# A change to a kernel

A Trainium2 kernel in Tile. Each change is traced through the code before it is run; then its result is given, and at the end why.

## The inputs

From the reference program:

~~~python
D_MODEL = 1024
BATCH = 1
SEQ = 512
DEPTH = 1
MEM_LEN = 256
POOL_WIDTH = D_MODEL // 2
POOL_WINDOWS = (2, 4, 8, 16)
POOL_GROUPS = len(POOL_WINDOWS)
POOL_GROUP_WIDTH = POOL_WIDTH // POOL_GROUPS
DIFF_HEADS = 4
DIFF_HEAD_DIM = 64
DIFF_V_DIM = 2 * DIFF_HEAD_DIM
Q_WIDTH = DIFF_HEADS * 2 * DIFF_HEAD_DIM
ATTN_WIDTH = DIFF_HEADS * DIFF_V_DIM
MIX_WIDTH = POOL_WIDTH + ATTN_WIDTH
IN_PROJ_WIDTH = POOL_WIDTH + 2 * Q_WIDTH + ATTN_WIDTH + MIX_WIDTH
Q_BLOCK = 128
ROPE_THETA = 10000.0
CROSS_HEADS = 4
CROSS_HEAD_DIM = D_MODEL // CROSS_HEADS
D_FF = 4 * D_MODEL
NORM_EPS = 1e-6
NEG_BIG = -1e30
kernel_name = "hybrid_pool_diffattn_gated_block"
_drawn_inputs = setup_inputs
def setup_inputs(seed: int = 0) -> dict:
    key = jax.random.key(seed)
    ks = jax.random.split(key, 24)
    f32 = jnp.float32
    def nrm(k, shape, scale):
        return jax.random.normal(k, shape, f32) * scale
    def gain(k, shape):
        return 1.0 + 0.02 * jax.random.normal(k, shape, f32)
    L = DEPTH
    return {
        "x": jax.random.normal(ks[0], (BATCH, SEQ, D_MODEL), f32),
        "mem": jax.random.normal(ks[1], (BATCH, MEM_LEN, D_MODEL), f32),
        "g_mix": gain(ks[2], (L, D_MODEL)),
        "w_in": nrm(ks[3], (L, D_MODEL, IN_PROJ_WIDTH), D_MODEL ** -0.5),
        "w_pool": nrm(ks[4], (L, POOL_GROUPS, POOL_GROUP_WIDTH, POOL_GROUP_WIDTH), POOL_GROUP_WIDTH ** -0.5),
        "pool_scale": gain(ks[5], (L, POOL_WIDTH)),
        "lambda_q1": nrm(ks[6], (L, DIFF_HEAD_DIM), 0.1),
        "lambda_k1": nrm(ks[7], (L, DIFF_HEAD_DIM), 0.1),
        "lambda_q2": nrm(ks[8], (L, DIFF_HEAD_DIM), 0.1),
        "lambda_k2": nrm(ks[9], (L, DIFF_HEAD_DIM), 0.1),
        "g_subln": gain(ks[10], (L, DIFF_V_DIM)),
        "w_out": nrm(ks[11], (L, MIX_WIDTH, D_MODEL), MIX_WIDTH ** -0.5),
        "g_cross": gain(ks[12], (L, D_MODEL)),
        "g_mem": gain(ks[13], (L, D_MODEL)),
        "w_cq": nrm(ks[14], (L, D_MODEL, D_MODEL), D_MODEL ** -0.5),
        "w_ckv": nrm(ks[15], (L, D_MODEL, 2 * D_MODEL), D_MODEL ** -0.5),
        "w_co": nrm(ks[16], (L, D_MODEL, D_MODEL), D_MODEL ** -0.5),
        "g_mlp": gain(ks[17], (L, D_MODEL)),
        "w_up": nrm(ks[18], (L, D_MODEL, D_FF), D_MODEL ** -0.5),
        "w_down": nrm(ks[19], (L, D_FF, D_MODEL), D_FF ** -0.5),
        "g_final": gain(ks[20], (D_MODEL,)),
    }
def setup_inputs(seed=0):
    import zlib
    import numpy as np
    out = dict(_drawn_inputs(seed))
    spreads = {}
    factors = {'g_mix': 4.334,
     'pool_scale': 8.0,
     'lambda_q1': 6.903,
     'lambda_k2': 8.0,
     'g_subln': 24.222,
     'g_cross': 8.0,
     'g_mem': 8.0,
     'g_mlp': 12.853,
     'g_final': 8.795}
    for name, (base, spread) in spreads.items():
        noise = np.random.default_rng([zlib.crc32(name.encode()), seed]).standard_normal(out[name].shape)
        drawn = base * np.exp(spread * noise) if base else spread * noise
        out[name] = jnp.asarray(drawn.astype(out[name].dtype))
    for name, factor in factors.items():
        out[name] = (out[name] * factor).astype(out[name].dtype)
    return out
~~~

## The kernel

This version passes the check below.

~~~python
import heapq
import math
from contextlib import ExitStack, nullcontext
import numpy as np
import concourse.bass as bass
import concourse.tile as tile
from concourse import mybir
from concourse._compat import with_exitstack
F32 = mybir.dt.float32
F32R = mybir.dt.float32r
AF = mybir.ActivationFunctionType
ALU = mybir.AluOpType
AX = mybir.AxisListType
P = 128
T = 512
D = 1024
KC = D // P
NT = T // P
M = 256
MT = M // P
FF = 4096
NG = FF // (P * KC)
H = 4
EPS = 1e-6
LAM_INIT = 0.8 - 0.6 * math.exp(-0.3 * 0)
WINDOWS = (2, 4, 8, 16)
PAD = 16
START, SPACE, SOFTMAX, ATTEND, FINISH, POOLING = 20, 6, 15, 3, 6, 23
MEMIN, EARLY, LATE = 16, [4, 5, 6, 0, 1], [2, 7, 3]
WARM = 8
ON_POOL = (1, 3, 5, 7), (1, 3, 5)
STAT1, STATM, TURN = 16, 20, 5
RIGHT_START, RIGHT_SPACE = 12, 10
CO_ORDER = 0, 4, 1, 5, 2, 6, 3, 7
PARTS = "A11", "A12", "A21", "A22"
ORDER = "A11", "A12", "s1", "s2", "s3", "A22", "s4"
FIRST_ORDER = "A11", "s1", "A12", "s2", "s3", "A22", "s4"
PLAN = "k0 q0 q1 k1 q2 q3 g4 k2 g5 g6 k3 g7 u0 u1 u2 u3 g0 g1 g2 g3"
G_MIX, G_CROSS, G_MEM, G_MLP, PSCALE, GSUB, LAMS = 0, 8, 16, 24, 32, 36, 37
NG_COL = LAMS
NVEC = 4 * 64
COS, SIN, MASK, RCNT = 0, 512, 1024, 1536
NCST = RCNT + 4 * PAD
@with_exitstack
def block_kernel(ctx: ExitStack, tc: tile.TileContext, x0g, xT, memT, wv, wm, wst, wcq, wdn, wckv, wpool, vecs, csts, idn, gfin, out):
    nc = tc.nc
    ctx.enter_context(tc.manual_schedule(engines={mybir.EngineType.PE}))
    pool = ctx.enter_context(tc.tile_pool(name="sb", bufs=1))
    early = ExitStack()
    apool = early.enter_context(tc.tile_pool(name="early", bufs=1))
    mid, late = {}, {}
    psum = ctx.enter_context(tc.tile_pool(name="ps", bufs=1, space=bass.MemoryType.PSUM))
    nc.scalar.add_instruction(
        mybir.InstLoadActFuncSet(
            name=nc.get_next_instruction_name(), act_func_set_id=6, ins=[], outs=[],
            engine=mybir.EngineType.Activation,
        )
    )
    uid = [0]
    def nm(s):
        uid[0] += 1
        return f"{s}_{uid[0]}"
    EARLY_TAGS = ("at", "gate", "padu", "pad", "cst")
    LATE_TAGS = ("mraw", "mhl", "sums", "few")
    MID_TAGS = ("mfac", "mraw")
    def sb(tag, shape, bufs, dt=F32):
        if tag in MID_TAGS and not late:
            return mid["pool"].tile(shape, dt, tag=tag, name=nm(tag), bufs=bufs)
        p = apool if tag in EARLY_TAGS else late["pool"] if tag in LATE_TAGS else pool
        return p.tile(shape, dt, tag=tag, name=nm(tag), bufs=bufs)
    def tmp(dt=F32):
        return sb("tmp", [P, T], 10, dt)
    def small(n=1):
        return sb("small", [P, 4], 24)[:, :n]
    def pair(tag, bufs):
        return sb(tag, [P, 2, T], bufs, F32R)
    def ps(tag, bufs):
        return psum.tile([P, T], F32, tag=tag, name=nm(tag), bufs=bufs)
    def acc():
        return ps("acc", 2)
    def f(ap):
        return ap.bitcast(F32)
    V = nc.vector
    G = nc.gpsimd
    WPOOL = ()
    ROPE_E, MERGE_E, MLO_E, ZLO_E = G, G, G, G
    S = nc.scalar
    def mm3(o, lh, ll, rh, rl, start, stop):
        nc.tensor.matmul(o, lh, rh, start=start, stop=False)
        nc.tensor.matmul(o, lh, rl, start=False, stop=False)
        nc.tensor.matmul(o, ll, rh, start=False, stop=stop)
    def split(hi, lo, src, eng=V):
        S.copy(hi, src)
        eng.tensor_tensor(lo, src, f(hi), op=ALU.subtract)
    home = sb("vx", [P, 608], 1)
    vx = home[:, :NG_COL + T]
    vec = vx[:, :NG_COL]
    cst = sb("cst", [P, NCST], 1)
    nc.sync.dma_start(vx, x0g)
    cos_r = cst[:, COS:COS + T]
    sin_r = cst[:, SIN:SIN + T]
    mask = cst[:, MASK:MASK + T]
    ident = sb("ident", [P, P], 1)
    idle = tmp(mybir.dt.bfloat16)
    V.memset(idle, 0.0)
    warm = ps("acc", 2)
    for j in range(WARM):
        nc.tensor.matmul(warm, idle[:, :P], idle, start=j == 0, stop=j == WARM - 1)
    eps = home[:, 560:561]
    V.memset(eps, EPS)
    one_f = sb("onef", [P, P], 1)
    V.memset(one_f, 1.0)
    ones = sb("ones", [P, P], 1, F32R)
    V.tensor_copy(ones, one_f)
    blocks = []
    def add(src):
        blocks.append(src)
        return len(blocks) - 1
    raw, ready = {}, {}
    def fetch(key, src, tag, bufs):
        if key not in raw:
            raw[key] = sb(tag, [P, D], bufs)
            nc.sync.dma_start(raw[key], src)
        return raw[key]
    def part(key, name):
        return (wcq if key[0] == "cq" else wst)[4 * key[1] + PARTS.index(name)]
    def load(i):
        if i >= len(blocks):
            return
        key = blocks[i]
        if isinstance(key, tuple):
            name, n = key[2], 3 if key[0] == "cq" else 5
            if name in ("s1", "s3"):
                first, then = ("A22", "A21") if name == "s1" else ("A21", "A11")
                if key not in raw:
                    r = fetch(key, part(key, first), "mraw", n)
                    nc.gpsimd.dma_start(r, part(key, then), accum_op=ALU.add)
            elif name in PARTS:
                fetch(key, part(key, name), "mraw" if name == "A11" else "wraw", n if name == "A11" else 3)
        elif i < 2 and i not in raw:
            r = raw[i] = sb("wraw", [P, D], 3)
            nc.sync.dma_start(r[:, :T], blocks[i][:, :T])
            load_x(2 * i + 1)
            nc.sync.dma_start(r[:, T:], blocks[i][:, T:])
        else:
            fetch(i, blocks[i], "wraw", 3)
    def combined(key):
        if key[2] in ("s2", "s4"):
            r = raw[key[:2] + ("s1",)]
            V.tensor_tensor(r, r, raw[key[:2] + ("A11" if key[2] == "s2" else "A12",)], op=ALU.add)
            return r
        return raw[key]
    def prep(i):
        if i >= len(blocks) or i in ready:
            return
        load(i)
        r = combined(blocks[i]) if isinstance(blocks[i], tuple) else raw[i]
        if i in SPARE:
            hi, lo = (sb("mix", [P, 2, T], 8, F32R).rearrange("p a t -> p (a t)") for _ in range(2))
        elif i >= FIRST_UP and (i - FIRST_UP + 4) % 5 > 2:
            hi = sb("mhl", [P, D], 4, F32R)
            lo = sb("mhl", [P, D], 4, F32R)
        else:
            hi = sb("whi", [P, D], 3, F32R)
            lo = sb("wlo", [P, D], 3, F32R)
        if i == 0:
            V.tensor_copy(hi[:, :T], r[:, :T])
            V.tensor_tensor(lo[:, :T], r[:, :T], f(hi[:, :T]), op=ALU.subtract)
            split(hi[:, T:], lo[:, T:], r[:, T:])
        elif i == 1:
            for c in (slice(T), slice(T, D)):
                split(hi[:, c], lo[:, c], r[:, c])
        else:
            split(hi, lo, r, G if i in WPOOL else V)
        ready[i] = (hi, lo)
    def weights(i):
        far = 4 if i >= FIRST_UP else 0
        for j in range(i, i + 4 + far):
            if j < FIRST_CQ or (mid if j < FIRST_UP else late):
                load(j)
        for j in range(i, i + 3 + far // 2):
            if j < FIRST_CQ or (mid if j < FIRST_UP else late):
                prep(j)
        return ready.pop(i)
    def rsqrt(dst, ssum, scale, v, l, by=None):
        V.tensor_scalar(v, ssum, scale, EPS, op0=ALU.mult, op1=ALU.add)
        S.activation(l, ssum, AF.Ln, bias=eps, scale=scale)
        S.activation(dst, l, AF.Exp, scale=-0.5)
        S.activation(l, dst, AF.Square)
        V.scalar_tensor_tensor(l, l, -0.5, v, op0=ALU.mult, op1=ALU.mult)
        if by is not None:
            by(dst)
        V.scalar_tensor_tensor(dst, l, 1.5, dst, op0=ALU.add, op1=ALU.mult)
    def split_sq(sq, w, eng=V):
        hi = tmp(F32R)[:, :w]
        lo = tmp(F32R)[:, :w]
        split(hi, lo, sq, eng)
        return hi, lo
    def bcast_sum(o, hi, lo):
        nc.tensor.matmul(o, ones, hi, start=True, stop=False)
        nc.tensor.matmul(o, ones, lo, start=False, stop=True)
    def rstd_full(sp, scratch, w=T):
        o = ps("tr", 2)[:, :w]
        bcast_sum(o, *sp)
        r = sb("rstd", [P, w], 1) if w == T else sb("mrstd", [P, w + 48], 1)[:, :w]
        rsqrt(r, o, 1.0 / D, scratch, tmp()[:, :w])
        return r
    def rstd_rows(sp, n):
        hi, lo = sp
        o = ps("tr", 2)
        for i in range(n):
            c = slice(i * P, (i + 1) * P)
            nc.tensor.matmul(o[:, 2 * i:2 * i + 2], hi[:, c], ones[:, :2], start=True, stop=False)
            nc.tensor.matmul(o[:, 2 * i:2 * i + 2], lo[:, c], ones[:, :2], start=False, stop=True)
        r = sb("rrow", [P, 16], 2)[:, :2 * n]
        rsqrt(r, o[:, :2 * n], 1.0 / D, sb("rscr", [P, 8], 4)[:, :2 * n], sb("rscr", [P, 8], 4)[:, :2 * n])
        return r
    def accumulate(ss, k, src, w=T):
        if k == 0:
            S.activation(ss, src, AF.Square)
        else:
            sq = tmp()[:, :w]
            S.activation(sq, src, AF.Square)
            V.tensor_tensor(ss, ss, sq, op=ALU.add)
    def scaled(hi, lo, src, g):
        S.activation(hi, src, AF.Copy, scale=g)
        V.scalar_tensor_tensor(lo, src, g, f(hi), op0=ALU.mult, op1=ALU.subtract)
    clock = [0]
    due = []
    def after(steps, fn, *args):
        heapq.heappush(due, (clock[0] + steps, uid[0], fn, args))
        uid[0] += 1
    def run_due():
        while due and due[0][0] <= clock[0]:
            _, _, fn, args = heapq.heappop(due)
            fn(*args)
    def tick(n=1):
        for _ in range(n):
            clock[0] += 1
            run_due()
    def flush():
        while due:
            clock[0] = max(clock[0], due[0][0])
            run_due()
    def tile_mm(o, w, rhs, ks=range(KC), first=True, last=True):
        ks = list(ks)
        for n, k in enumerate(ks):
            c = slice(k * P, (k + 1) * P)
            mm3(o, w[0][:, c], w[1][:, c], rhs[k][0], rhs[k][1],
                first and n == 0, last and n == len(ks) - 1)
            tick()
    WU, WQ, WK, WGATE, WOUT, WCO = 0, 4, 8, 12, 20, 28
    base = {"u": WU, "q": WQ, "k": WK, "g": WGATE}
    plan = [(e[0], int(e[1])) for e in
            PLAN.split()]
    where = {}
    for k in range(4):
        where["v", k] = add(wv[k])
    for kind, m in plan:
        where[kind, m] = add(wm[base[kind] + m])
    for m in range(KC):
        where["out", m] = add(wm[WOUT + m])
    for m in range(KC):
        where["mk", m] = add(wckv[m])
    for half in range(2):
        for k in range(4):
            where["mv", half, k] = add(wckv[KC + 4 * half + k])
    FIRST_CQ = len(blocks)
    for n in range(2):
        for name in ORDER:
            where["cq", n, name] = add(("cq", n, name))
    for m in CO_ORDER:
        where["co", m] = add(wm[WCO + m])
    FIRST_UP = len(blocks)
    for g in range(NG):
        for n in (2 * g, 2 * g + 1):
            for name in FIRST_ORDER if n == 0 else ORDER:
                where["up", n, name] = add(("up", n, name))
        for m in range(KC):
            where["dn", g, m] = add(wdn[KC * g + m])
    SPARE = [where["dn", NG - 1, m] for m in (4, 6, 7)]
    def W(*key):
        return weights(where[key])
    xr = {0: vx[:, NG_COL:]}
    xg = {}
    ss = sb("ss", [P, T], 1)
    st = {}
    def load_x(k):
        xr[k] = tmp()
        nc.sync.dma_start(xr[k], xT[:, k, :])
    def x_in(k):
        pr = pair("xg", 8)
        scaled(pr[:, 0, :], pr[:, 1, :], xr[k], vec[:, G_MIX + k:G_MIX + k + 1])
        xg[k] = (pr[:, 0, :], pr[:, 1, :])
    load(0)
    x_in(0)
    prep(0)
    x_in(1)
    load_x(2)
    load(1)
    for k in range(4, KC):
        load_x(k)
        if k % 2:
            load(k // 2)
    nc.sync.dma_start(cst, csts)
    nc.sync.dma_start(ident, idn)
    def lambdas():
        lvec = tmp()[:, :NVEC]
        nc.gpsimd.dma_start(lvec, vecs)
        few = sb("lam", [P, 16], 1)
        lam, lsum, gsub = few[:, :4], few[:, 4:8], few[:, 8:9]
        for j in range(2):
            b = 128 * j
            V.tensor_tensor(lvec[:, b:b + 64], lvec[:, b:b + 64], lvec[:, b + 64:b + 128], op=ALU.mult)
            V.tensor_reduce(lsum[:, j:j + 1], lvec[:, b:b + 64], axis=AX.X, op=ALU.add)
            S.activation(lam[:, j:j + 1], lsum[:, j:j + 1], AF.Exp)
        V.tensor_tensor(lam[:, 2:3], lam[:, 0:1], lam[:, 1:2], op=ALU.subtract)
        V.tensor_scalar(lam[:, 3:4], lam[:, 2:3], LAM_INIT, None, op0=ALU.add)
        V.tensor_scalar(gsub, vec[:, GSUB:GSUB + 1], 1.0 - LAM_INIT, None, op0=ALU.mult)
        st["lam"], st["gsub"] = lam[:, 3:4], gsub
    def v_proj():
        o = [ps("sc", 3), ps("sc", 3), ps("sc", 3), ps("av", 1)]
        tbs = [slice(i * P, (i + 1) * P) for i in range(NT)]
        for b in range(4):
            wh, wl = W("v", b)
            for kk in range(2):
                k = 2 * b + kk
                if k not in xg:
                    x_in(k)
                c = slice(kk * T, (kk + 1) * T)
                for i, tb in enumerate(tbs):
                    nc.tensor.matmul(o[i], xg[k][0][:, tb], wh[:, c], start=k == 0, stop=False)
                for i, tb in enumerate(tbs):
                    nc.tensor.matmul(o[i], xg[k][1][:, tb], wh[:, c], start=False, stop=False)
                for i, tb in enumerate(tbs):
                    nc.tensor.matmul(o[i], xg[k][0][:, tb], wl[:, c], start=False, stop=k == KC - 1)
                accumulate(ss, k, xr[k])
        sp = split_sq(ss, T)
        def stats():
            r = rstd_full(sp, ss)
            st["rstd"] = r
            rr = rstd_rows(sp, NT)
            V.tensor_tensor(cos_r, cos_r, r, op=ALU.mult)
            V.tensor_tensor(sin_r, sin_r, r, op=ALU.mult)
            vs = []
            for i in range(NT):
                vh = sb("vr", [P, T], 8, F32R)
                vl = sb("vr", [P, T], 8, F32R)
                scaled(vh, vl, o[i], rr[:, 2 * i:2 * i + 1])
                vs.append((vh, vl))
            st["v"] = vs
            lambdas()
        after(3, stats)
    def qk_proj(which, h):
        o = acc()
        tile_mm(o, W(which, h), xg)
        a, b = tmp(), tmp()
        for j in range(4):
            S.copy(b[32 * (j ^ 1):32 * (j ^ 1) + 32, :], o[32 * j:32 * j + 32, :])
        V.tensor_tensor(a, o, cos_r, op=ALU.mult)
        ROPE_E.tensor_tensor(b, b, sin_r, op=ALU.mult)
        nc.gpsimd.tensor_tensor(a, a, b, op=ALU.add)
        s = pair("s", 6)
        top, bot = slice(0, 64), slice(64, 128)
        S.copy(s[top, 0, :], a[top, :])
        V.tensor_tensor(s[bot, 0, :], a[top, :], f(s[top, 0, :]), op=ALU.subtract)
        S.copy(s[bot, 1, :], a[bot, :])
        V.tensor_tensor(s[top, 1, :], a[bot, :], f(s[bot, 1, :]), op=ALU.subtract)
        st[which, h] = s
        if which == "k":
            z = pair("s", 6)
            nc.sync.dma_start(f(z[top, :, :]), f(s[bot, :, :]))
            nc.sync.dma_start(f(z[bot, :, :]), f(s[top, :, :]))
            st["z", h] = z
    def scores(h, i):
        q, k, z = st["q", h], st["k", h], st["z", h]
        n = P * (i + 1)
        tb = slice(i * P, (i + 1) * P)
        es, sm = [], small(2)
        for c in range(2):
            o = ps("sc", 3)
            nc.tensor.matmul(o[:, :n], q[:, c, tb], k[:, c, :n], start=True, stop=False)
            nc.tensor.matmul(o[:, :n], q[:, c, tb], z[:, c, :n], start=False, stop=True)
            e, mn = tmp(), small()
            with tc.high_priority():
                V.tensor_tensor_reduce(e[:, :n], o[:, :n], mask[:, T - n:], -0.125, 3.0e38,
                                       ALU.add, ALU.min, mn)
                S.activation(e[:, :n], e[:, :n], AF.Exp, bias=mn, scale=-1.0, accum_out=sm[:, c:c + 1])
            es.append(e)
        V.reciprocal(sm, sm)
        V.tensor_tensor(sm[:, 1:2], sm[:, 1:2], st["lam"], op=ALU.mult)
        S.activation(es[1][:, :n], es[1][:, :n], AF.Copy, scale=sm[:, 1:2])
        V.scalar_tensor_tensor(es[0][:, :n], es[0][:, :n], sm[:, 0:1], es[1][:, :n],
                               op0=ALU.mult, op1=ALU.subtract)
        after(SOFTMAX, flip, h, i, es[0])
    def flip(h, i, a):
        if i == 0:
            st["at", h] = (sb("at", [P, NT, T], 2, F32R), sb("at", [P, NT, T], 2, F32R))
        at = st["at", h]
        n = P * (i + 1)
        tr = ps("tr", 2)
        for b in range(i + 1):
            nc.tensor.transpose(tr[:, b * P:(b + 1) * P], a[:, b * P:(b + 1) * P], ident)
        src = tr[:, :n].rearrange("p (b t) -> p b t", t=P)
        split(at[0][:, :i + 1, i * P:(i + 1) * P], at[1][:, :i + 1, i * P:(i + 1) * P], src)
        if i == NT - 1:
            after(ATTEND, attend, h)
    def attend(h):
        at = st["at", h]
        o = ps("av", 1)
        e = slice(h * P, (h + 1) * P)
        for b in range(NT):
            vh, vl = st["v"][b]
            mm3(o[:, b * P:], vh[:, e], vl[:, e], at[0][:, b, b * P:], at[1][:, b, b * P:],
                b == 0, b == NT - 1)
        sq = tmp()
        S.activation(sq, o, AF.Square)
        sp = split_sq(sq, T)
        def finish():
            s = ps("tr", 2)
            bcast_sum(s, *sp)
            y = tmp()
            rsqrt(y, s, 1.0 / P, sq, tmp(),
                  lambda r: V.scalar_tensor_tensor(r, o, st["gsub"], r, op0=ALU.mult, op1=ALU.mult))
            merge(4 + h, y)
        after(FINISH, finish)
    gate, mixed, pooled = {}, {}, {}
    def gate_proj(m):
        o = acc()
        tile_mm(o, W("g", m), xg)
        g = sb("gate", [P, T], 3)
        V.tensor_tensor(g, o, st["rstd"], op=ALU.mult)
        t = tmp()
        S.activation(t, g, AF.Abs)
        S.activation(t, t, AF.Exp, scale=-1.0)
        S.activation(t, t, AF.Ln, bias=one_f[:, 0:1])
        V.scalar_tensor_tensor(g, g, 0.0, t, op0=ALU.min, op1=ALU.subtract)
        S.activation(g, g, AF.Exp)
        gate[m] = g
        if m in pooled:
            merge(m, pooled[m])
    def merge(m, y):
        eng = MERGE_E if m < 4 else V
        eng.tensor_tensor(y, y, gate.pop(m), op=ALU.mult)
        pr = pair("mix", 8)
        split(pr[:, 0, :], pr[:, 1, :], y, MLO_E if m < 4 else V)
        mixed[m] = (pr[:, 0, :], pr[:, 1, :])
    def pool_weights():
        r = sb("wraw", [P, D], 3)[:, :T]
        nc.sync.dma_start(r, wpool)
        p = pair("s", 6)
        split(p[:, 0, :], p[:, 1, :], r)
        st["wp"] = p
    def u_proj(g):
        if g == 0:
            pool_weights()
        w = WINDOWS[g]
        o = acc()
        tile_mm(o, W("u", g), xg)
        u = sb("padu", [P, PAD + T], 2)
        V.memset(u[:, :PAD], 0.0)
        V.tensor_tensor(u[:, PAD:], o, st["rstd"], op=ALU.mult)
        cur, step = u, 1
        while step < w:
            nxt = sb("pad", [P, PAD + T], 2)
            V.memset(nxt[:, :PAD], 0.0)
            nc.gpsimd.tensor_tensor(nxt[:, PAD:], cur[:, PAD:], cur[:, PAD - step:PAD + T - step], op=ALU.add)
            cur, step = nxt, 2 * step
        z = tmp()
        V.scalar_tensor_tensor(z[:, PAD:], cur[:, 2 * PAD:], 1.0 / w, u[:, 2 * PAD:],
                               op0=ALU.mult, op1=ALU.subtract)
        V.tensor_tensor(z[:, :PAD], cur[:, PAD:2 * PAD], cst[:, RCNT + PAD * g:RCNT + PAD * (g + 1)], op=ALU.mult)
        V.tensor_tensor(z[:, :PAD], z[:, :PAD], u[:, PAD:2 * PAD], op=ALU.subtract)
        sp = split_sq(z, T, ZLO_E)
        after(POOLING, pool_mix, g, sp)
    def pool_mix(g, sp):
        y = ps("tr", 2)
        c = slice(g * P, (g + 1) * P)
        mm3(y, st["wp"][:, 0, c], st["wp"][:, 1, c], sp[0], sp[1], True, True)
        if g % 2 == 0:
            st["pooled"] = sb("s", [P, 2, T], 6)
        t = st["pooled"][:, g % 2, :]
        S.activation(t, y, AF.Copy, scale=vec[:, PSCALE + g:PSCALE + g + 1])
        pooled[g] = t
        if g in gate:
            merge(g, t)
    v_proj()
    tiles = {"q": lambda m: qk_proj("q", m), "k": lambda m: qk_proj("k", m), "g": gate_proj, "u": u_proj}
    for n, (kind, m) in enumerate(plan):
        if n == 2:
            for j in range(H * NT):
                after(START + SPACE * j, scores, j // NT, j % NT)
        tiles[kind](m)
    res = {}
    def residual(m, o):
        t = res[m]
        V.tensor_tensor(t, o, t, op=ALU.add)
    def projection(key, rhs, early, late, done, between=None, order=range(KC)):
        held = []
        for m in order[:3]:
            w = W(key, m)
            o = ps("sc", 3)
            tile_mm(o, w, rhs, early, True, False)
            held.append((o, w))
        if between:
            between()
        for m, (o, w) in zip(order, held):
            tile_mm(o, w, rhs, late, False, True)
            done(m, o)
        for m in order[3:]:
            o = acc()
            tile_mm(o, W(key, m), rhs, early + late)
            done(m, o)
    def mem_in():
        mg = {}
        sm = sb("ssm", [P, M], 1)
        for k2 in range(KC // 2):
            t = st["mem"][k2 // 2][:, k2 % 2 * T:(k2 % 2 + 1) * T]
            pr = pair("s", 6)
            for kk in range(2):
                k = 2 * k2 + kk
                c = slice(kk * M, (kk + 1) * M)
                scaled(pr[:, 0, c], pr[:, 1, c], t[:, c], vec[:, G_MEM + k:G_MEM + k + 1])
                accumulate(sm, k, t[:, c], M)
                mg[k] = (pr[:, 0, c], pr[:, 1, c])
        st["mg"] = mg
        sp = split_sq(sm, M)
        def stats():
            st["mrstd"] = rstd_full(sp, sm, M)
            st["mrow"] = rstd_rows(sp, MT)
        after(STATM, stats)
    def mem_k(m):
        o = acc()[:, :M]
        tile_mm(o, W("mk", m), st["mg"])
        t = tmp()[:, :M]
        V.tensor_tensor(t, o, st["mrstd"], op=ALU.mult)
        if m % 2 == 0:
            st["mkp"] = pair("mix", 8)
        p, c = st["mkp"], slice((m % 2) * M, (m % 2 + 1) * M)
        split(p[:, 0, c], p[:, 1, c], t)
        st["mk", m] = (p[:, 0, c], p[:, 1, c])
    def mem_v(half):
        o = [acc(), acc()] if half else [ps("sc", 3), ps("sc", 3)]
        for b in range(4):
            wh, wl = W("mv", half, b)
            for kk in range(2):
                k = 2 * b + kk
                c = slice(kk * T, (kk + 1) * T)
                for i in range(MT):
                    tb = slice(i * P, (i + 1) * P)
                    mm3(o[i], st["mg"][k][0][:, tb], st["mg"][k][1][:, tb], wh[:, c], wl[:, c],
                        k == 0, k == KC - 1)
                    tick()
        for i in range(MT):
            p = pair("mix", 8)
            scaled(p[:, 0, :], p[:, 1, :], o[i], st["mrow"][:, 2 * i:2 * i + 1])
            st["mv", half, i] = (p[:, 0, :], p[:, 1, :])
    A, B = slice(0, M), slice(M, T)
    class Right(dict):
        def __init__(self, col, tag, bufs, tag2, bufs2):
            super().__init__((n, {}) for n in ("B11", "T1", "B21", "B22", "T2", "T3", "T4"))
            self.col, self.pair, self.pair2 = col, (tag, bufs), (tag2, bufs2)
            self.kept, self.half, self.rest = {}, None, []
        def parts(self, name, k, pr, c):
            self[name][k] = (pr[:, 0, c], pr[:, 1, c])
        def gain(self, m):
            return vec[:, self.col + m:self.col + m + 1]
        def add(self, m):
            k, t, g = m % 4, res[m], self.gain(m)
            x = tmp()
            pr = pair(*self.pair)
            if m < 4:
                S.activation(x, t, AF.Copy, scale=g)
                V.tensor_tensor(x[:, B], x[:, A], x[:, B], op=ALU.subtract)
                self.kept[k] = x[:, B]
                split(pr[:, 0, :], pr[:, 1, :], x)
                self.parts("B11", k, pr, A)
                self.parts("T1", k, pr, B)
                return
            S.activation(x, t, AF.Copy, scale=g)
            b12 = tmp()[:, :M]
            S.activation(b12, res[k][:, B], AF.Copy, scale=self.gain(k))
            y = tmp()
            V.scalar_tensor_tensor(y[:, A], x[:, B], -1.0, self.kept[k], op0=ALU.mult, op1=ALU.subtract)
            V.tensor_tensor(y[:, B], x[:, B], b12, op=ALU.subtract)
            p2 = pair(*self.pair2)
            split(p2[:, 0, :], p2[:, 1, :], y)
            self.parts("T2", k, p2, A)
            self.parts("T3", k, p2, B)
            self.parts("B21", k, pr, A)
            self.parts("B22", k, pr, B)
            if m < KC - 1:
                self.finish(k, x, y, pr)
            else:
                self.rest.append((k, x, y, pr))
        def finish(self, k, x, y, pr):
            split(pr[:, 0, :], pr[:, 1, :], x)
            V.scalar_tensor_tensor(y[:, A], y[:, A], -1.0, x[:, A], op0=ALU.mult, op1=ALU.subtract)
            if k % 2 == 0:
                self.half = pair(*self.pair2)
            c = slice(k % 2 * M, k % 2 * M + M)
            split(self.half[:, 0, c], self.half[:, 1, c], y[:, A])
            self.parts("T4", k, self.half, c)
        def last(self):
            for r in self.rest:
                self.finish(*r)
    ss1 = sb("ss", [P, T], 1)
    rcross = Right(G_CROSS, "xg", 8, "mfac", 6)
    def done_out(m, o):
        residual(m, o)
        accumulate(ss1, m, res[m])
    middle = ExitStack()
    def settle():
        flush()
        early.close()
        mid["pool"] = middle.enter_context(tc.tile_pool(name="mid", bufs=1))
        for m in range(KC):
            res[m] = sb("vr", [P, T], 8)
            nc.sync.dma_start(res[m], xT[:, m, :])
        st["mem"] = [sb("mraw", [P, D], 3) for _ in range(2)]
        for j, t in enumerate(st["mem"]):
            nc.sync.dma_start(t, memT[:, 4 * j:4 * j + 4, :])
        after(MEMIN, mem_in)
    projection("out", mixed, EARLY, LATE, done_out, settle)
    sp1 = split_sq(ss1, T)
    def stats1():
        r = rstd_rows(sp1, NT)
        st["r1"] = [r[:, 2 * i:2 * i + 1] for i in range(NT)]
        V.tensor_scalar(r, r, 1.0 / 16.0, None, op0=ALU.mult)
    after(STAT1, stats1)
    cross_o = {}
    def cross_scores(h, tag, bufs):
        es = []
        for j in range(NT // 2):
            o = ps(tag, bufs)
            for b in range(2):
                i = 2 * j + b
                tb = slice(i * P, (i + 1) * P)
                for c in range(2):
                    q, k = st["cq", 2 * h + c], st["mk", 2 * h + c]
                    mm3(o[:, b * M:(b + 1) * M], q[0][:, tb], q[1][:, tb], k[0], k[1], c == 0, c == 1)
            mx, sm = small(2), small(2)
            V.tensor_reduce(mx, o.rearrange("p (b m) -> p b m", b=2), axis=AX.X, op=ALU.max, negate=True)
            e = tmp()
            for b in range(2):
                c, r = slice(b * M, (b + 1) * M), st["r1"][2 * j + b]
                V.tensor_tensor(mx[:, b:b + 1], mx[:, b:b + 1], r, op=ALU.mult)
                S.activation(e[:, c], o[:, c], AF.Exp, bias=mx[:, b:b + 1], scale=r, accum_out=sm[:, b:b + 1])
            V.reciprocal(sm, sm)
            for b in range(2):
                c = slice(b * M, (b + 1) * M)
                V.tensor_scalar(e[:, c], e[:, c], sm[:, b:b + 1], None, op0=ALU.mult)
            es.append(e)
        st["p", h] = es
    def cross_transpose(h):
        pt = pair("mfac", 6), pair("mfac", 6)
        for j, e in enumerate(st["p", h]):
            tr = ps("tr", 2)
            for c in range(MT):
                for b in range(2):
                    nc.tensor.transpose(tr[:, (2 * c + b) * P:(2 * c + b + 1) * P],
                                        e[:, b * M + c * P:b * M + (c + 1) * P], ident)
            src = tr.rearrange("p (c t) -> p c t", c=MT)
            split(pt[0][:, :, j * M:(j + 1) * M], pt[1][:, :, j * M:(j + 1) * M], src)
        st["pt", h] = pt
    def cross_out(h):
        pt = st["pt", h]
        for dc in range(2):
            o = ps("av", 1) if (h, dc) in ((0, 0), (3, 1)) else acc()
            m = 2 * h + dc
            c = slice((m % 4) * P, (m % 4) * P + P)
            for i in range(MT):
                vh, vl = st["mv", m // 4, i]
                mm3(o, vh[:, c], vl[:, c], pt[0][:, i, :], pt[1][:, i, :], i == 0, i == MT - 1)
            pr = pair("xg", 8)
            split(pr[:, 0, :], pr[:, 1, :], o)
            cross_o[m] = (pr[:, 0, :], pr[:, 1, :])
    for m in range(KC):
        after(RIGHT_START + RIGHT_SPACE * m, rcross.add, m)
    after(RIGHT_START + RIGHT_SPACE * KC, rcross.last)
    for m in range(KC):
        mem_k(m)
    mem_v(0)
    mem_v(1)
    def seven(key, n, order, factors, finish):
        u, five = {}, None
        def plus(new, o, old):
            if new not in u:
                u[new] = tmp()
            V.tensor_tensor(u[new], o, u[old], op=ALU.add)
        for name in order:
            o = ps("sc", 3)
            block_product(W(key, n, name), factors[RIGHT[name]], o)
            if name == "A11":
                u["P1"] = tmp()
                S.copy(u["P1"], o)
            elif name == "s2":
                plus("U2", o, "P1")
            elif name == "s1":
                five = o
            elif name == "s3":
                plus("U3", o, "U2")
                plus("C22", five, "U3")
                u["U4"] = u["U2"]
                plus("U4", five, "U2")
                finish("22", u["C22"], -1.0)
            elif name == "A12":
                plus("C11", o, "P1")
                finish("11", u["C11"], 1.0)
            elif name == "A22":
                u["C21"] = u["U3"]
                plus("C21", o, "U3")
                finish("21", u["C21"], -1.0)
            elif name == "s4":
                u["C12"] = u["U4"]
                plus("C12", o, "U4")
                finish("12", u["C12"], 1.0)
    def two(t):
        return t.rearrange("p (j t) -> p j t", j=2)
    RIGHT = {"A11": "B11", "s2": "T2", "s1": "T1", "s3": "T3", "A12": "B21", "A22": "T4", "s4": "B22"}
    def block_product(w, rhs, o):
        for i in range(2):
            for k in range(4):
                e = slice((4 * i + k) * P, (4 * i + k + 1) * P)
                mm3(o[:, i * M:(i + 1) * M], w[0][:, e], w[1][:, e], *rhs[k], k == 0, k == 3)
                if k % 2:
                    tick()
    def quads(tag, bufs, store, j0):
        x, y = ((pair(tag, bufs), pair(tag, bufs)) for _ in range(2))
        for i in range(2):
            store(j0 + i, (x[0][:, i, :], x[1][:, i, :]))
            store(j0 + 2 + i, (y[0][:, i, :], y[1][:, i, :]))
        return {c: (q[0][:, :, h], q[1][:, :, h])
                for c, q, h in (("11", x, A), ("12", x, B), ("21", y, A), ("22", y, B))}
    def cross_query(n):
        def store(m, p):
            st["cq", m] = p
        q = quads("s", 6, store, 4 * n)
        def finish(c, t, sign):
            hi, lo = q[c]
            t = two(t)
            if sign > 0:
                split(hi, lo, t)
            else:
                S.activation(hi, t, AF.Copy, scale=sign)
                V.scalar_tensor_tensor(lo, t, sign, f(hi), op0=ALU.mult, op1=ALU.subtract)
        seven("cq", n, ORDER, rcross, finish)
    cross_query(0)
    after(2, cross_scores, 1, "acc", 2)
    after(7, cross_scores, 0, "acc", 2)
    after(23, cross_transpose, 1)
    after(26, cross_transpose, 0)
    cross_query(1)
    flush()
    cross_scores(3, "sc", 3)
    cross_out(1)
    cross_scores(2, "sc", 3)
    cross_transpose(3)
    cross_out(0)
    cross_out(3)
    after(2, cross_transpose, 2)
    after(7, cross_out, 2)
    right = Right(G_MLP, "mix", 8, "s", 6)
    def done_co(m, o):
        with tc.high_priority() if m in CO_ORDER[-2:] else nullcontext():
            residual(m, o)
            right.add(m)
        if m == KC - 1:
            right.last()
    def renew():
        flush()
        middle.close()
        late["pool"] = ctx.enter_context(tc.tile_pool(name="late", bufs=1))
    projection("co", cross_o, [0, 1, 2, 3, 6, 7], [4, 5], done_co, renew, CO_ORDER)
    sums = sb("sums", [P, 24], 1)
    rows = {}
    def square_sum(t, i, col):
        S.activation(tmp(), rows[t, i], AF.Square, accum_out=sums[:, col:col + 1])
    def turn(i, t):
        o = ps("tr", 2) if t % 2 else acc()
        for j in range(4):
            nc.tensor.transpose(o[:, j * P:(j + 1) * P], res[4 * i + j][:, t * P:(t + 1) * P], ident)
        rows[t, i] = sb("vr", [P, T], 8)
        S.copy(rows[t, i], o)
        square_sum(t, i, NT * i + t)
        if i and t == NT - 1:
            v = sums[:, :NT]
            V.tensor_tensor(v, v, sums[:, NT:2 * NT], op=ALU.add)
            V.tensor_scalar(v, v, 1.0 / D, EPS, op0=ALU.mult, op1=ALU.add)
            V.reciprocal(sums[:, 2 * NT:3 * NT], v)
    for i in range(2):
        for t in range(NT):
            after(TURN + NT * i + t, turn, i, t)
    def gather(t, i, o):
        y = rows[t, i]
        V.scalar_tensor_tensor(y, o, sums[:, 2 * NT + t:2 * NT + t + 1], y, op0=ALU.mult, op1=ALU.add)
    gf = []
    def norm(t):
        few = sb("few", [P, 8], 4)
        x, v, l, r = (few[:, j:j + 1] for j in range(4))
        c = 3 * NT + 2 * t
        V.tensor_tensor(x, sums[:, c:c + 1], sums[:, c + 1:c + 2], op=ALU.add)
        V.tensor_scalar(v, x, 1.0 / D, EPS, op0=ALU.mult, op1=ALU.add)
        S.activation(l, v, AF.Ln)
        S.activation(r, l, AF.Exp, scale=-0.5)
        V.tensor_tensor(l, r, r, op=ALU.mult)
        V.scalar_tensor_tensor(l, l, -0.5, v, op0=ALU.mult, op1=ALU.mult)
        V.scalar_tensor_tensor(r, l, 1.5, r, op0=ALU.add, op1=ALU.mult)
        for i in range(2):
            y = rows[t, i]
            if i:
                V.scalar_tensor_tensor(y, y, r, gf[0][:, T:], op0=ALU.mult, op1=ALU.mult)
            else:
                S.activation(y, y, AF.Copy, scale=r)
            queue = nc.scalar if t == NT - 1 and i == 0 else nc.sync
            queue.dma_start(out[t * P:(t + 1) * P, i * T:(i + 1) * T], y)
    def up_set(n, act, j0):
        q = quads("xg", 8, act.__setitem__, j0)
        def finish(c, t, sign):
            hi, lo = q[c]
            t = two(t)
            S.activation(t, t, AF.Relu, scale=sign)
            S.activation(t, t, AF.Square)
            split(hi, lo, t)
        seven("up", n, FIRST_ORDER if n == 0 else ORDER, right, finish)
    def down_part(o, t, act, ks, wt, first, last):
        for kk, k in enumerate(ks):
            e, c = slice(kk * T, (kk + 1) * T), slice(t * P, (t + 1) * P)
            mm3(o, act[k][0][:, c], act[k][1][:, c], wt[0][:, e], wt[1][:, e], first and kk == 0, last and kk == 1)
            tick()
    def down(g, act):
        for i in range(2):
            ws = []
            for h in range(2):
                o = [ps("tr", 2) if h else acc() for _ in range(2)]
                for b in range(4):
                    if not h:
                        ws.append(W("dn", g, 4 * i + b))
                    for t in range(2):
                        down_part(o[t], 2 * h + t, act, (2 * b, 2 * b + 1), ws[b], b == 0, b == 3)
                for t in range(2):
                    gather(2 * h + t, i, o[t])
    def last_down(g, act):
        gf.append(sb("mraw", [P, D], 5))
        nc.sync.dma_start(gf[0], gfin)
        ws = {}
        for h in range(2):
            for i in range(2):
                o = [ps("tr", 2) if i else acc() for _ in range(2)]
                steps = [(b, t) for b in range(4) for t in range(2)]
                if h and i:
                    steps = [(b, t) for t in range(2) for b in range(4)]
                for b, t in steps:
                    if (i, b) not in ws:
                        ws[i, b] = W("dn", g, 4 * i + b)
                    down_part(o[t], 2 * h + t, act, (2 * b, 2 * b + 1), ws[i, b], b == 0, b == 3)
                    if b == 3:
                        r = 2 * h + t
                        with tc.high_priority():
                            gather(r, i, o[t])
                            square_sum(r, i, 3 * NT + 2 * r + i)
                            if i:
                                norm(r)
                            else:
                                V.tensor_tensor(rows[r, 0], rows[r, 0], gf[0][:, :T], op=ALU.mult)
    for g in range(NG):
        act = {}
        for n in (2 * g, 2 * g + 1):
            up_set(n, act, 4 * (n % 2))
        (last_down if g == NG - 1 else down)(g, act)
    flush()
def _mtiles(w):
    k, n = w.shape
    return w.reshape(k // P, P, n // P, P).transpose(2, 1, 0, 3).reshape(n // P, P, k)
def _ntiles(w):
    k, n = w.shape
    return (w.reshape(k // (2 * P), 2, P, n // T, T).transpose(3, 0, 2, 1, 4)
            .reshape(-1, P, 2 * T))
def _constants():
    c = np.zeros((P, NCST), np.float32)
    e = -np.arange(0, 64, 2, dtype=np.float32) / np.float32(64)
    inv = (10000.0 ** e.astype(np.float64)).astype(np.float32)
    ang = np.arange(T, dtype=np.float32)[:, None] * inv[None, :]
    cos, sin = np.cos(ang).T, np.sin(ang).T
    for j in range(4):
        c[32 * j:32 * j + 32, COS:COS + T] = cos
        c[32 * j:32 * j + 32, SIN:SIN + T] = sin if j % 2 else -sin
    q, k = np.arange(P)[:, None], np.arange(P)[None, :]
    c[:, MASK + T - P:MASK + T] = np.where(k > q, np.float32(-1e30), np.float32(0))
    for g, w in enumerate(WINDOWS):
        cnt = np.minimum(np.arange(PAD) + 1, w).astype(np.float32)
        c[:, RCNT + PAD * g:RCNT + PAD * (g + 1)] = np.float32(1) / cnt
    return c
def _layout(i):
    w_in = i["w_in"][0]
    col = lambda a: a.reshape(-1, P).T
    wm = np.concatenate(
        [_mtiles(w_in[:, :1536]), _mtiles(w_in[:, 2048:]), _mtiles(i["w_out"][0]),
         _mtiles(i["w_co"][0])])
    wst = (i["w_up"][0].reshape(2, 4, P, NG, 2, 2, 2, P).transpose(3, 4, 5, 0, 2, 6, 1, 7)
           .reshape(NG * 8, P, D))
    wcq = (i["w_cq"][0].reshape(2, 4, P, 2, 2, 2, P).transpose(3, 4, 0, 2, 5, 1, 6)
           .reshape(8, P, D))
    wdn = (i["w_down"][0].reshape(NG, 4, 2, P, 2, T).transpose(0, 4, 1, 3, 2, 5)
           .reshape(NG * KC, P, D))
    wckv = np.concatenate([_mtiles(i["w_ckv"][0][:, :D]), _ntiles(i["w_ckv"][0][:, D:])])
    lams = np.concatenate([i[n][0] for n in ("lambda_q1", "lambda_k1", "lambda_q2", "lambda_k2")])
    xT = i["x"][0].reshape(T, KC, P).transpose(2, 1, 0)
    gains = [col(i[n]) for n in ("g_mix", "g_cross", "g_mem", "g_mlp", "pool_scale", "g_subln")]
    return {
        "x0g": np.concatenate(gains + [xT[:, 0, :]], axis=1),
        "xT": xT,
        "memT": i["mem"][0].reshape(M, KC, P).transpose(2, 1, 0),
        "wv": _ntiles(w_in[:, 1536:2048]),
        "wm": wm,
        "wst": wst,
        "wcq": wcq,
        "wdn": wdn,
        "wckv": wckv,
        "wpool": i["w_pool"][0].transpose(1, 0, 2).reshape(P, T),
        "vecs": np.broadcast_to(lams, (P, NVEC)),
        "csts": _constants(),
        "idn": np.eye(P, dtype=np.float32),
        "gfin": np.broadcast_to(i["g_final"], (P, D)),
    }
def kernel(**inputs):
    import concourse.bacc as bacc
    from concourse.bass_utils import run_bass_kernel_spmd
    arrays = {n: np.ascontiguousarray(a) for n, a in
              _layout({k: np.asarray(v) for k, v in inputs.items()}).items()}
    nc = bacc.Bacc("TRN2", target_bir_lowering=False, num_devices=1)
    args = [nc.dram_tensor(n, a.shape, mybir.dt.from_np(a.dtype), kind="ExternalInput").ap()
            for n, a in arrays.items()]
    args.append(nc.dram_tensor("out", (T, D), F32, kind="ExternalOutput").ap())
    with tile.TileContext(nc, schedule_with_timeline_sim=True) as tc:
        block_kernel(tc, *args)
    r = run_bass_kernel_spmd(nc, [arrays], core_ids=[0])
    return np.ascontiguousarray(r.results[0]["out"].reshape(1, T, D))
~~~

## The check

Each version is built for the chip and then run in the instruction-level simulator with its race detector on. The run must end, and the outputs must be finite and agree with the reference within bounds. A version can fail by a data race, a semaphore race, a deadlock, NaN or inf, wrong values, a read of memory that it has not written, or a refusal by the build. The simulator fills memory that was never written with NaN and refuses most reads of bytes that still belong to an earlier tile. Tile gives a tile its slot at its first write; tiles of one tag take their slots in the order in which the code first writes them, while other ready work may be reordered; a deadlock over slots is found when the kernel is built.

## Change 1, to the kernel above

~~~diff
--- before.py
+++ after.py
@@ -34,6 +34,8 @@
 CO_ORDER = 0, 4, 1, 5, 2, 6, 3, 7
 PARTS = "A11", "A12", "A21", "A22"
 ORDER = "A11", "A12", "s1", "s2", "s3", "A22", "s4"
+CHAIN_ORDER = "A11", "s3", "s2", "A12", "s1", "A22", "s4"
+CHAIN_LIST = "A11", "s3", "s1", "s2", "A12", "A22", "s4"
 FIRST_ORDER = "A11", "s1", "A12", "s2", "s3", "A22", "s4"
 PLAN = "k0 q0 q1 k1 q2 q3 g4 k2 g5 g6 k3 g7 u0 u1 u2 u3 g0 g1 g2 g3"
 G_MIX, G_CROSS, G_MEM, G_MLP, PSCALE, GSUB, LAMS = 0, 8, 16, 24, 32, 36, 37
@@ -85,10 +87,10 @@
     WPOOL = ()
     ROPE_E, MERGE_E, MLO_E, ZLO_E = G, G, G, G
     S = nc.scalar
-    def mm3(o, lh, ll, rh, rl, start, stop):
-        nc.tensor.matmul(o, lh, rh, start=start, stop=False)
-        nc.tensor.matmul(o, lh, rl, start=False, stop=False)
-        nc.tensor.matmul(o, ll, rh, start=False, stop=stop)
+    def mm3(o, lh, ll, rh, rl, start, stop, free=False):
+        nc.tensor.matmul(o, lh, rh, start=start, stop=False, skip_group_check=free)
+        nc.tensor.matmul(o, lh, rl, start=False, stop=False, skip_group_check=free)
+        nc.tensor.matmul(o, ll, rh, start=False, stop=stop, skip_group_check=free)
     def split(hi, lo, src, eng=V):
         S.copy(hi, src)
         eng.tensor_tensor(lo, src, f(hi), op=ALU.subtract)
@@ -116,7 +118,7 @@
     def add(src):
         blocks.append(src)
         return len(blocks) - 1
-    raw, ready = {}, {}
+    raw, ready, made = {}, {}, set()
     def fetch(key, src, tag, bufs):
         if key not in raw:
             raw[key] = sb(tag, [P, D], bufs)
@@ -151,8 +153,9 @@
             return r
         return raw[key]
     def prep(i):
-        if i >= len(blocks) or i in ready:
+        if i >= len(blocks) or i in made:
             return
+        made.add(i)
         load(i)
         r = combined(blocks[i]) if isinstance(blocks[i], tuple) else raw[i]
         if i in SPARE:
@@ -178,7 +181,7 @@
         for j in range(i, i + 4 + far):
             if j < FIRST_CQ or (mid if j < FIRST_UP else late):
                 load(j)
-        for j in range(i, i + 3 + far // 2):
+        for j in range(i, i + 3 + far // 4):
             if j < FIRST_CQ or (mid if j < FIRST_UP else late):
                 prep(j)
         return ready.pop(i)
@@ -274,7 +277,7 @@
     FIRST_UP = len(blocks)
     for g in range(NG):
         for n in (2 * g, 2 * g + 1):
-            for name in FIRST_ORDER if n == 0 else ORDER:
+            for name in CHAIN_LIST if n > 1 else ORDER if n else FIRST_ORDER:
                 where["up", n, name] = add(("up", n, name))
         for m in range(KC):
             where["dn", g, m] = add(wdn[KC * g + m])
@@ -682,14 +685,14 @@
         mem_k(m)
     mem_v(0)
     mem_v(1)
-    def seven(key, n, order, factors, finish):
+    def seven(key, n, order, factors, finish, bank={}):
         u, five = {}, None
         def plus(new, o, old):
             if new not in u:
                 u[new] = tmp()
             V.tensor_tensor(u[new], o, u[old], op=ALU.add)
         for name in order:
-            o = ps("sc", 3)
+            o = bank.get(name) or ps("sc", 3)
             block_product(W(key, n, name), factors[RIGHT[name]], o)
             if name == "A11":
                 u["P1"] = tmp()
@@ -715,14 +718,16 @@
                 u["C12"] = u["U4"]
                 plus("C12", o, "U4")
                 finish("12", u["C12"], 1.0)
+    own = []
     def two(t):
         return t.rearrange("p (j t) -> p j t", j=2)
     RIGHT = {"A11": "B11", "s2": "T2", "s1": "T1", "s3": "T3", "A12": "B21", "A22": "T4", "s4": "B22"}
-    def block_product(w, rhs, o):
+    def block_product(w, rhs, o, onto=False):
         for i in range(2):
             for k in range(4):
                 e = slice((4 * i + k) * P, (4 * i + k + 1) * P)
-                mm3(o[:, i * M:(i + 1) * M], w[0][:, e], w[1][:, e], *rhs[k], k == 0, k == 3)
+                mm3(o[:, i * M:(i + 1) * M], w[0][:, e], w[1][:, e], *rhs[k],
+                    not onto and i == 0 and k == 0, i == 1 and k == 3, True)
                 if k % 2:
                     tick()
     def quads(tag, bufs, store, j0):
@@ -814,15 +819,42 @@
                 S.activation(y, y, AF.Copy, scale=r)
             queue = nc.scalar if t == NT - 1 and i == 0 else nc.sync
             queue.dma_start(out[t * P:(t + 1) * P, i * T:(i + 1) * T], y)
+    def chained(key, n, factors, finish):
+        x, y, w = ps("sc", 3), own[n % 2], ps("sc", 3)
+        u, seven = tmp(), tmp()
+        for name in CHAIN_ORDER:
+            o = x if name in ("A11", "A12") else w if name in ("s3", "A22") else y
+            block_product(W(key, n, name), factors[RIGHT[name]], o, name in ("s2", "A12", "s1", "A22", "s4"))
+            if name == "A11":
+                S.copy(y, x)
+            elif name == "s3":
+                S.copy(seven, w)
+            elif name == "s2":
+                S.copy(u, y)
+            elif name == "A12":
+                finish("11", x, 1.0)
+            elif name == "s1":
+                V.tensor_tensor(seven, y, seven, op=ALU.add)
+                finish("22", seven, -1.0)
+            elif name == "A22":
+                V.tensor_tensor(u, w, u, op=ALU.add)
+                finish("21", u, -1.0)
+            elif name == "s4":
+                finish("12", y, 1.0)
     def up_set(n, act, j0):
         q = quads("xg", 8, act.__setitem__, j0)
         def finish(c, t, sign):
             hi, lo = q[c]
-            t = two(t)
-            S.activation(t, t, AF.Relu, scale=sign)
-            S.activation(t, t, AF.Square)
-            split(hi, lo, t)
-        seven("up", n, FIRST_ORDER if n == 0 else ORDER, right, finish)
+            r = two(tmp())
+            S.activation(r, two(t), AF.Relu, scale=sign)
+            S.activation(r, r, AF.Square)
+            split(hi, lo, r)
+        if n > 1:
+            chained("up", n, right, finish)
+        else:
+            if n:
+                own.extend(acc() for _ in range(2))
+            seven("up", n, ORDER if n else FIRST_ORDER, right, finish, {"A11": own[1], "s2": own[0]} if n else {})
     def down_part(o, t, act, ks, wt, first, last):
         for kk, k in enumerate(ks):
             e, c = slice(kk * T, (kk + 1) * T), slice(t * P, (t + 1) * P)
@@ -832,7 +864,7 @@
         for i in range(2):
             ws = []
             for h in range(2):
-                o = [ps("tr", 2) if h else acc() for _ in range(2)]
+                o = [ps("tr", 2) if h else ps("sc", 3) for _ in range(2)]
                 for b in range(4):
                     if not h:
                         ws.append(W("dn", g, 4 * i + b))
@@ -846,7 +878,7 @@
         ws = {}
         for h in range(2):
             for i in range(2):
-                o = [ps("tr", 2) if i else acc() for _ in range(2)]
+                o = [ps("tr", 2) if i else ps("sc", 3) for _ in range(2)]
                 steps = [(b, t) for b in range(4) for t in range(2)]
                 if h and i:
                     steps = [(b, t) for t in range(2) for b in range(4)]
~~~

### Trace

1. The diff in order.
- `CHAIN_ORDER` (issue order) and `CHAIN_LIST` (block-list order) are added.
- `mm3` gains `free`, passed as `skip_group_check`.
- `made` replaces `ready` as the guard in `prep`.
- Prep look-ahead for up/down blocks shrinks from `i..i+4` to `i..i+3`.
- The list for `n > 1` uses `CHAIN_LIST`.
- `seven` takes `bank`.
- `block_product` starts once per bank and takes `onto`.
- `own` holds two `acc` PSUM tiles.
- `chained` is new, with `sc` tiles x and w, y from `own`, and two `tmp` tiles.
- `finish` in `up_set` writes a fresh `tmp`.
- `down` and `last_down` take `sc` in place of `acc`.

2. Does one start per bank suffice? For A11 the flag is set only at i=0, k=0, on columns 0..255. The Trainium skill's PSUM page states that a first matmul clears the bits of the whole 2 KiB bank, and that a later one without the flag overwrites where the bit is clear. So i=1, k=0 overwrites columns 256..511, and k=1..3 accumulate. The second and third products of `mm3` add to the first. Every column is right, for `cross_query` and sets 0 and 1 as well.

3. Does s2 add onto data that ScalarE wrote? `S.copy(y, x)` fills y, then s2 runs with `onto`. The same page says engine writes neither set nor clear the bits, so y's bits must already be set by an earlier matmul. With n=1, `{"A11": own[1], "s2": own[0]}` runs both banks through `block_product` with a start, over all 512 columns and 128 partitions. Both banks end with every bit set. Afterwards own[0] serves n=2,4,6 and own[1] serves n=3,5,7, and s2, s1 and s4 are all in the onto tuple, so no start clears them.

4. Can another tile take those banks in between? `acc` has two slots. `turn` uses `acc()` for even t, at clocks +5..+12 after the projection; set 0 ticks 4 per block, 28 in all, so the turns are emitted before n=1. `down` and `last_down` now use `ps("sc", 3)`. Nothing else calls `acc()` after that. own[1] is written before own[0] (A11 before s2), which is harmless, since two slots are free once the turn copies end. The tiles stay live to n=6 and n=7.

5. Is the algebra kept? The old code has U2=P1+s2, U4=U2+s1, U3=U2+s3, C22=U3+s1, C11=P1+A12, C21=U3+A22, C12=U4+s4. In the new code y is P1, then U2, copied into u. x gains A12 and is C11. y gains s1 and is U4; `seven` = U4+s3 = C22. w = s3+A22, and u = w+U2 = C21. y gains s4 and is C12. Signs 1, -1, -1, 1 match. x was started by A11 and w by s3, so their bits are set when A12 and A22 add.

6. Are the engine accesses ordered? `S.copy(y, x)` precedes s2 on y; `S.copy(u, y)` precedes s1; the vector read of y precedes s4; `S.copy(seven, w)` precedes A22; `S.copy(y, x)` precedes A12 on x. Each is a pair on one declared tile, and Tile places the waits per tile and serialises two engines on a bank. x, y and w are distinct banks, so no collision follows.

7. Are the operands legal? `V.tensor_tensor(seven, y, seven)` and `(u, w, u)` have one PSUM input each. The scalar copy writes fp32 into PSUM, a 4-byte dtype. `finish` reads x or y in PSUM by activation and writes SBUF `r`; its shape `[P, 2, M]` matches `hi`. Local `seven` shadows the function only inside `chained`.

8. Weights out of list order. With A11=0, s3=1, s1=2, s2=3, A12=4, A22=5, s4=6, consumption is 0,1,3,4,2,5,6. weights(0) preps 0..3, weights(1) adds 4, weights(3) adds 5 and 6, weights(4) adds 7, and weights(2) spans 2..5. There 3 and 4 are already popped; `if i >= len(blocks) or i in made` stops a second split. Prep order stays ascending, so s1 is split before s2 alters its raw tile, and s2 before s4. raw A11 is loaded before s2 needs it and raw A12 before s4. weights(2) pops 2, still in `ready`.

9. Slots of hi and lo: does the delayed s1 jam them? Residue j%5 of 4 or 0 goes to `mhl` (two pairs); the rest go to `whi`/`wlo` (three). Set 2 starts at 22: s1=24 and s2=25 are `mhl`, A12=26 is `whi`. Both pairs fit, and the next `mhl`, 29, follows s2's release. Set 3 starts at 29: 31, 32, 33 are all `whi`, three slots. Set 5 starts at 51: 53 `whi`, 54 and 55 `mhl`. Set 7 starts at 73: 75 `mhl`, 76 and 77 `whi`. Just before A12 is consumed only s1 is an older live tile, so a slot always frees.

10. Slots in the down products. Group 0: 14..17 is m,m,w,w and 18..21 is w,m,m,w. Group 1: 36..39 is w,w,w,m and 40..43 is m,w,w,w. Group 2: 58..61 is w,m,m,w and 62..65 is w,w,m,m. Four held pairs fit each time. Last: 80 and 85 are `mhl`, 81, 82, 83 are `whi`, and 84, 86, 87 are `SPARE` in `mix`, whose Right factors are finished by then. All eight fit.

11. Raw slots. `mraw` has five: A11 goes at s2, s3 at its split, s1 at s4. Current s1 plus the next set's three makes four. `wraw` has three: A12 waits for s4's prep, which needs nothing loaded after A22.

12. PSUM `sc` and `tmp`. `chained` holds two of three `sc`; the next set's x takes the third and its w waits for C11's read, which depends on nothing later. `down` takes two at h=0, freed by `gather`. Set 1 in `seven` holds at most P1, C11, U2, U3, C22 and an `r`, below ten. `chained` holds u, `seven` and an `r`. `xg` pairs for a new group wait for the previous down product, earlier in PE order.

13. What stays open: the printed lines do not show `skip_group_check` or the truth value of a tile in `bank.get(name) or ps("sc", 3)`; nothing printed makes either fail.

14. Weighing: no fault followed from any step. The riskiest access is s2 adding onto a ScalarE copy in `own`, closed by `{"A11": own[1], "s2": own[0]}`, which sets the bits, and by the move of `down` and `last_down` to `sc`. The second riskiest is the s1 order, closed by `made`. The forecast is a pass; any residue of doubt lies in a builder check or a slot deadlock.

Verdict before the run: it passes the check (chance of passing: 85 in 100).

### Result

The version passed the check. It also gave the right result on a Trainium2 chip.

## Why change 1 passed

A near version deadlocked:

~~~text
DeadlockException: Deadlock detected!
Tile mraw_962_4547 (needed by I-4548, InstDMACopy from kernel.py::125) is waiting for a slot of tag 'mraw' of pool 'late' (bufs=5); all of that tag's slots are held by mraw_831_3839, mraw_862_3937, mraw_869_3975, mraw_885_4043, mraw_959_4529.
Tile vr_873_3993 (needed by I-3994, InstTensorCopy from kernel.py::790) is waiting for a slot of tag 'vr' of pool 'sb' (bufs=8); all of that tag's slots are held by vr_461_1893, vr_462_1895, vr_463_1897, vr_464_1899, vr_465_1901, vr_466_1903, vr_467_1905, vr_468_1907.
[cut]
~~~

From that version to this one:

~~~diff
--- before.py
+++ after.py
@@ -278,5 +278,5 @@
     for g in range(NG):
         for n in (2 * g, 2 * g + 1):
-            for name in FIRST_ORDER if n == 0 else CHAIN_LIST:
+            for name in CHAIN_LIST if n > 1 else ORDER if n else FIRST_ORDER:
                 where["up", n, name] = add(("up", n, name))
         for m in range(KC):
@@ -778,5 +778,4 @@
         late["pool"] = ctx.enter_context(tc.tile_pool(name="late", bufs=1))
     projection("co", cross_o, [0, 1, 2, 3, 6, 7], [4, 5], done_co, renew, CO_ORDER)
-    own.extend(acc() for _ in range(2))
     sums = sb("sums", [P, 24], 1)
     rows = {}
@@ -784,5 +783,5 @@
         S.activation(tmp(), rows[t, i], AF.Square, accum_out=sums[:, col:col + 1])
     def turn(i, t):
-        o = ps("tr", 2)
+        o = ps("tr", 2) if t % 2 else acc()
         for j in range(4):
             nc.tensor.transpose(o[:, j * P:(j + 1) * P], res[4 * i + j][:, t * P:(t + 1) * P], ident)
@@ -851,8 +850,10 @@
             S.activation(r, r, AF.Square)
             split(hi, lo, r)
-        if n:
+        if n > 1:
             chained("up", n, right, finish)
         else:
-            seven("up", n, FIRST_ORDER, right, finish, {"A11": own[1], "s2": own[0]})
+            if n:
+                own.extend(acc() for _ in range(2))
+            seven("up", n, ORDER if n else FIRST_ORDER, right, finish, {"A11": own[1], "s2": own[0]} if n else {})
     def down_part(o, t, act, ks, wt, first, last):
         for kk, k in enumerate(ks):
~~~

The tightest place is the `turn` step. `res[0]` to `res[7]` fill all eight `vr` slots, and `rows[t, i]` draws on the same tag. `S.copy(rows[t, i], o)` for t=0 gets a slot only when one of `res[0..3]` is released, and all four turns of i=0 read those tiles. So four transposed PSUM tiles must be held before the first copy can run; i=1 repeats this with `res[4..7]`.

`o = ps("tr", 2) if t % 2 else acc()` supplies exactly four: two `tr` and two `acc`. Change 1 keeps that line and calls `own.extend(...)` only at n=1, after the eight turns, emitted within set 0.

The near version drew `own` from `acc` right after the projection, for set 0 to write, and wrote `o = ps("tr", 2)`. With two tiles the third turn waits for the first copy, and that copy waits for the third and fourth turns. The message shows an InstTensorCopy waiting for a `vr` slot, with eight consecutively numbered tiles holding all slots. After `v_proj` only `settle` and `turn` draw on that tag, so the holders are `res[0]` to `res[7]` and the waiter is a row copy. The third turn's wait on `tr` is not printed (the message is cut). The `mraw` wait is likely downstream, since PE is in `manual_schedule`.

The rule is slot counting, from the code and the message. Accumulating onto the scalar copies is sound because n=1 sets both banks' bits, by the Trainium skill's PSUM page.

The trace in hindsight. Steps 3, 5 and 8 carried the forecast: the `has_written` bits, the algebra and the weight order all recount correctly. Step 4 came nearest to the real risk: it placed the turns at +5..+12 inside set 0's 28 ticks, and so before `own`. But it took "once the turn copies end" for granted and did not ask whether those copies can get a `vr` slot; that needs four PSUM tiles held together. The pass settles step 13's two open doubts for this build, `skip_group_check` and `bank.get(name) or ps("sc", 3)`, and the slot deadlock feared in step 14. The chip run gave the right result as well.

To carry over. When a change reserves PSUM slots for long, count how many tiles of that tag an earlier step must hold at once before its first copy out can get a slot, especially where the copies' destination shares a tag with the sources still being read.
